# A change to a kernel

A Trainium2 kernel in Tile for eight cores. Each change is traced through the code before it is run; then its result is given, and at the end why.

## The inputs

From the reference program:

~~~python
D_MODEL = 2048
BATCH = 1
SEQ = 256
DEPTH = 2
CHUNK = 64
EPS = 1e-6
N_EVEN = (DEPTH + 1) // 2
N_ODD = DEPTH // 2
GMLP_BLOCK = 128
A_HEADS = 8
A_HEAD_DIM = D_MODEL // 2 // A_HEADS
D_A = A_HEADS * A_HEAD_DIM
POOL_WINDOWS = (2, 4, 8, 16)
B_GROUPS = len(POOL_WINDOWS)
B_GROUP_DIM = D_MODEL // 2 // B_GROUPS
D_B = B_GROUPS * B_GROUP_DIM
C_HEADS = 16
Q_LORA = 512
KV_LORA = 512
NOPE_DIM = 128
ROPE_DIM = 64
V_DIM = 128
ROPE_THETA = 10000.0
Q_BLOCK = 128
D_FF = -(-8 * D_MODEL // (3 * 256)) * 256
kernel_name = "hybrid_gmlp_pool_mla_stream_trunk"
_drawn_inputs = setup_float32
def setup_float32(seed: int = 0) -> dict:
    key = jax.random.key(0)
    ks = jax.random.split(key, 24)
    f32 = jnp.float32
    def w(k, shape, fan_in):
        return jax.random.normal(k, shape, f32) * (fan_in ** -0.5)
    def gain(k, shape):
        return 1.0 + 0.05 * jax.random.normal(k, shape, f32)
    return {
        'x': jax.random.normal(ks[0], (BATCH, SEQ, D_MODEL), f32),
        'g_mix': gain(ks[1], (DEPTH, D_MODEL)),
        'g_ffn': gain(ks[2], (DEPTH, D_MODEL)),
        'g_final': gain(ks[3], (D_MODEL,)),
        'w_in_ab': w(ks[4], (N_EVEN, D_MODEL, 2 * D_A + D_B), D_MODEL),
        'g_v': gain(ks[5], (N_EVEN, D_A)),
        'w_s': w(ks[6], (N_EVEN, A_HEADS, GMLP_BLOCK, GMLP_BLOCK), GMLP_BLOCK),
        'b_s': 1.0 + 0.1 * jax.random.normal(ks[7], (N_EVEN, A_HEADS, GMLP_BLOCK), f32),
        'w_pool': w(ks[8], (N_EVEN, B_GROUPS, B_GROUP_DIM, B_GROUP_DIM), B_GROUP_DIM),
        'pool_scale': 1.0 + 0.1 * jax.random.normal(ks[9], (N_EVEN, D_B), f32),
        'w_out_ab': w(ks[10], (N_EVEN, D_A + D_B, D_MODEL), D_A + D_B),
        'w_in_c': w(ks[11], (N_ODD, D_MODEL, Q_LORA + KV_LORA + ROPE_DIM), D_MODEL),
        'g_cq': gain(ks[12], (N_ODD, Q_LORA)),
        'g_ckv': gain(ks[13], (N_ODD, KV_LORA)),
        'w_uq': w(ks[14], (N_ODD, Q_LORA, C_HEADS * (NOPE_DIM + ROPE_DIM)), Q_LORA),
        'w_ukv': w(ks[15], (N_ODD, KV_LORA, C_HEADS * (NOPE_DIM + V_DIM)), KV_LORA),
        'w_out_c': w(ks[16], (N_ODD, C_HEADS * V_DIM, D_MODEL), C_HEADS * V_DIM),
        'w_gate': w(ks[17], (DEPTH, D_MODEL, D_FF), D_MODEL),
        'w_up': w(ks[18], (DEPTH, D_MODEL, D_FF), D_MODEL),
        'w_down': w(ks[19], (DEPTH, D_FF, D_MODEL), D_FF),
    }
def setup_float32(seed=0):
    import zlib
    import numpy as np
    out = dict(_drawn_inputs(seed))
    spreads = {}
    factors = {'g_v': 3.106, 'g_cq': 8.0, 'g_ckv': 6.845}
    for name, (base, spread) in spreads.items():
        noise = np.random.default_rng([zlib.crc32(name.encode()), seed]).standard_normal(out[name].shape)
        drawn = base * np.exp(spread * noise) if base else spread * noise
        out[name] = __import__('jax').numpy.asarray(drawn.astype(out[name].dtype))
    for name, factor in factors.items():
        out[name] = (out[name] * factor).astype(out[name].dtype)
    return out
def setup_inputs():
    return {k: jnp.asarray(v).astype(jnp.bfloat16) for k, v in setup_float32(0).items()}
~~~

## The kernel

This version passes the check below. Lines that stand in the diff are not repeated here, as marked.

~~~python
import numpy as np
from contextlib import ExitStack
from concourse import mybir
import concourse.bass as bass
BF = mybir.dt.bfloat16
HF = mybir.dt.float16
F32 = mybir.dt.float32
# ... lines 8 to 21 stand in the diff
        "w_s": (None, A8, None, None),
        "b_s": (None, A8, None),
        "w_pool": (None, ("core_a", "core_b"), None, "hbm"),
        "pool_scale": (None, A8),
        "w_out_ab": (None, None, A8),
        "w_uq": (None, None, A8),
        "w_ukv": (None, None, A8),
        "w_out_c": (None, None, A8),
        "w_gate": (None, None, A8),
        "w_up": (None, None, A8),
        "w_down": (None, None, A8),
# ... lines 33 to 39 stand in the diff
            cnt = min(tt + 1, win)
            b[max(0, tt - win + 1):tt + 1, tt] = 1.0 / cnt
            b[tt, tt] -= 1.0
        out[g, :, 0:256] = b[0:128, :]
        out[g, :, 256:384] = b[128:256, 128:256]
    return out
def rope_table():
    pos = np.arange(256, dtype=np.float32)
    inv = (10000.0 ** (-np.arange(0, 64, 2, dtype=np.float32) / 64)).astype(np.float32)
    ang = inv[:, None] * pos[None, :]
    c, s = np.cos(ang), np.sin(ang)
    cos = np.concatenate([c, c, c, c], 0)
    sin = np.concatenate([-s, s, -s, s], 0)
    return np.stack([cos, sin], 1).astype(np.float32)
def kernel(tc, ins, outs):
    nc = tc.nc
    out = outs[0]
    ET = mybir.EngineType
    es = ExitStack()
    with es:
        W = es.enter_context(tc.sbuf_pool(name="w", bufs=1))
        C = es.enter_context(tc.sbuf_pool(name="c", bufs=1))
        T = es.enter_context(tc.sbuf_pool(name="t", bufs=2))
        P = es.enter_context(tc.psum_pool(name="p", bufs=1))
        es.enter_context(tc.manual_schedule(engines={ET.PE, ET.SP, ET.Pool, ET.DVE, ET.Activation}))
        band_d = nc.inline_tensor(band_table().reshape(4 * 128, 384), name="bandtab")
        rope_d = nc.inline_tensor(rope_table().reshape(128, 512), name="ropetab")
# ... lines 67 to 155 stand in the diff
        indm = C.tile([128, 128], BF, name="indm")
        nc.vector.memset(indm[:], 0.0)
        nc.vector.memset(indm[0:1, 0:64], 1.0)
        stats = []
        for i in range(2):
            st = C.tile([128, 256], F32, name=f"stat{i}")
            nc.gpsimd.memset(st[:], 0.0)
            stats.append(st)
        stats = [stats[i % 2] for i in range(5)]
        qr = [C.tile([128, 256], HF, name=f"qr{h}") for h in range(2)]
# ... lines 166 to 172 stand in the diff
        xb = [C.tile([128, 8, 256], HF, name=f"xb{j}", tag=f"xb{j}") for j in range(2)]
        xc = xa
        at = C.tile([128, 4, 256], HF, name="at_tail")
        ap_ = [C.tile([128, 8, 256], HF, name=f"act{i}") for i in range(5)]
        ya = ap_[0:2]
        cbuf = ap_[2]
        vst = C.tile([128, 8, 2], F32, name="vst")
        fst = [C.tile([128, 8, 1], F32, name=f"fst{b}") for b in range(2)]
        cur = {}
        def open_cc(n, shared):
            cm = tc.collective(replica_groups=GROUPS, shared_outs=shared, sems=n)
            cur["cm"] = cm
            cur["cc"] = cm.__enter__()
            cur["i"] = 0
        def close_cc():
            cur["cm"].__exit__(None, None, None)
        def ag(dst, src, pat="R p f -> S p R f", **kw):
            cc = cur["cc"]
            s = cc.sems[cur["i"]]
            cur["i"] += 1
            n = cc.remote_dma_broadcast_einops(dst, src, remote_sem=s, repeat=pat, **kw)
            cc.wait_inc(s, n, acquire=[dst])
        STAT = "R p f -> S (R p) f"
        def mm(o, l, r, st, sp):
            nc.tensor.matmul(o, l, r, start=st, stop=sp, skip_group_check=True)
        epst = C.tile([128, 1], F32, name="epst")
        nc.vector.memset(epst[:], EPS)
        def rsqrt(o, ms, scale=1.0):
            nc.scalar.activation(o, ms, ACTF.Sqrt, bias=epst[:, 0:1], scale=scale)
            nc.vector.reciprocal(o, o)
        def sumsq_row(sqs, nm):
            ps = sm("ss_" + nm)
# ... lines 205 to 218 stand in the diff
                xg = T.tile([128, 256], HF, name="xg_" + nm, tag="xg")
            res = C.tile([128, 256], F32, name="res_" + nm, tag="res", bufs=4)
            nc.vector.tensor_add(res[:], ps, res_old)
            if want_g:
                nc.vector.tensor_scalar_mul(xg[:], res[:], gf[:, gcol_next:gcol_next + 1])
            return res, xg
        def sq_of(res, nm):
# ... lines 226 to 268 stand in the diff
        vsq = C.tile([128, 2, 128], F32, name="vsq", tag="sE")
        zt = C.tile([128, 2, 256], HF, name="zt", tag="sG")
        for b in range(2):
            nc.scalar.activation(vt[:, b, :], pzv[b][:, 256:384], ACTF.Gelu_apprx_tanh, scale=rsc[:, b:b + 1])
            nc.scalar.activation(vsq[:, b, :], vt[:, b, :], ACTF.Square, accum_out=vss[:, b:b + 1])
# ... lines 274 to 281 stand in the diff
            mm(pd[c][:, 0:256], zt[:, 0, c * 128:c * 128 + 128], band[:, 0:256], True, False)
            mm(pd[c][:, 128:256], zt[:, 1, c * 128:c * 128 + 128], band[:, 256:384], False, True)
            nc.vector.tensor_copy(dt_[:, c, :], pd[c][:, 0:256])
        py = gup("py")
# ... lines 286 to 293 stand in the diff
        nc.scalar.activation(ut[:], u1[:], ACTF.Gelu_apprx_tanh)
        vs2 = C.tile([128, 2], F32, name="vs2")
        rsv = C.tile([128, 2], F32, name="rsv")
        nc.vector.reduce_sum(vs2[:], vst[:].rearrange("p r b -> p b r"), axis=AX.X)
        rsqrt(rsv[:], vs2[:], 1.0 / 1024)
        pmix = gup("pmix")
        for b in range(2):
            nc.vector.tensor_scalar_mul(vh_[:, b, :], vt[:, b, :], rsv[:, b:b + 1])
            mm(pmix[:, b * 128:b * 128 + 128], vh_[:, b, :], wst[:], True, True)
# ... lines 303 to 321 stand in the diff
                sq.append(sq_of(res[:], f"{nm}{j}"))
            return rr, sq
        def send_stat(sq, stat, nm):
# ... lines 325 to 341 stand in the diff
                    if i == 5:
                        mm(p[:, 0:256], wmix[:, kt, :], x2[j][:, r, :], j == 0 and r == 0, last)
                    else:
                        mm(p[:, 0:256], wg[:, kt, i * 128:i * 128 + 128], x2[j][:, r, :], j == 0 and r == 0, last)
                        mm(p[:, 256:512], wu[:, kt, i * 128:i * 128 + 128], x2[j][:, r, :], False, last)
            def finish(i, rs):
                p = pairs[i]
                if i == 5:
                    tt = T.tile([128, 256], F32, name=f"tt{nm}", tag="tt", bufs=1)
                    nc.vector.tensor_mul(tt[:], p[:, 0:256], rs[:])
                    uu = T.tile([64, 256], F32, name=f"uu{nm}", tag="uu", bufs=1)
                    nc.scalar.copy(uu[:], tt[64:128, :])
                    sg = T.tile([64, 256], F32, name=f"sgt{nm}", tag="sgt", bufs=1)
                    nc.scalar.activation(sg[:], tt[0:64, :], ACTF.Silu)
                    ta = T.tile([64, 256], HF, name=f"ta{nm}", tag="ta", bufs=1)
                    nc.vector.tensor_mul(ta[:], sg[:], uu[:])
                    ag(at[:], ta[:], "R (p q) f -> S (R p) q f", sizes={"q": 4})
                else:
                    tg = T.tile([128, 2, 256], HF, name=f"tg{nm}{i}", tag="tg", bufs=2)
                    nc.vector.tensor_mul(tg[:], p[:].rearrange("p (a t) -> p a t", a=2), rs[:].unsqueeze(1).to_broadcast([128, 2, 256]))
                    sg = T.tile([128, 256], HF, name=f"sg{nm}{i}", tag="sg", bufs=2)
                    nc.scalar.activation(sg[:], tg[:, 0, :], ACTF.Silu)
# ... lines 364 to 393 stand in the diff
        load_wd(1, wd1)
        w_qq = W.tile([128, 2, 4, 128], BF, name="w_qq", tag="wmix")
        w_qr, w_qs = w_qq[:, 0], w_qq[:, 1]
        uqh = w_uq[:].rearrange("p k (h n) -> p k h n", h=2)
        for h in range(2):
            nc.vector.tensor_copy(w_qr[:, :, h * 64:h * 64 + 64], uqh[:, :, h, 128:192])
            nc.vector.tensor_copy(w_qs[:, :, h * 64:h * 64 + 32], uqh[:, :, h, 160:192])
            nc.vector.tensor_copy(w_qs[:, :, h * 64 + 32:h * 64 + 64], uqh[:, :, h, 128:160])
        nc.vector.tensor_copy(w_kr[:, :, 64:96], w_kr[:, :, 32:64])
        nc.vector.tensor_copy(w_kr[:, :, 96:128], w_kr[:, :, 0:32])
        send_stat(sq2, stats[2], "2")
        pc = acc("pc")
        pk = gup("pkr")
        for j in range(2):
            for r in range(8):
# ... lines 409 to 438 stand in the diff
        pqr = gup("pqr")
        for h in range(2):
            for k in range(4):
                mm(pqk[h][:, 0:256], w_uq[:, k, 192 * h:192 * h + 128], cbuf[:, k, :], k == 0, k == 3)
            for k in range(4):
                mm(pqk[h][:, 256:512], w_ukv[:, k, 256 * h:256 * h + 128], cbuf[:, 4 + k, :], False, k == 3)
            if h == 0:
                for k in range(4):
# ... lines 447 to 459 stand in the diff
                vv = w_ukv[:, k, :].rearrange("p (h n) -> p h n", h=2)[:, :, 128:256]
                mm(pv[b][:, 0:256], cbuf[:, 4 + k, b * 128:b * 128 + 128], vv, k == 0, k == 3)
# ... lines 462 to 480 stand in the diff
                nk = 128 * (qb + 1)
                o0 = 256 * qb
                s = pS[h][:, o0:o0 + nk]
                qs = slice(qb * 128, qb * 128 + 128)
                mm(s, qn[h][:, qs], kn[h][:, 0:nk], qb == 0, False)
                mm(s, qr[h][:, qs], kr[:, 0:nk], False, False)
                mm(pS[h][:, o0 + nk - 64:o0 + nk], indm[:], negt[:], False, True)
        ptile = [C.tile([128, 3, 128], HF, name=f"ptile{h}") for h in range(2)]
        mx = C.tile([128, 4], F32, name="mx")
        nm_ = C.tile([128, 4], F32, name="nmx")
        ssum = C.tile([128, 4], F32, name="ssum")
        rinv = C.tile([128, 4], F32, name="rinv")
        pts = [None, None]
        for h in range(2):
            for qb in range(2):
                nk = 128 * (qb + 1)
                i = 2 * h + qb
# ... lines 498 to 505 stand in the diff
            for k in range(3):
                nc.tensor.transpose(pT[:, 128 * k:128 * k + 128], ptile[h][:, k, :], eyeh[:])
            pts[h] = C.tile([128, 384], HF, name=f"pts{h}")
            nc.vector.tensor_copy(pts[h][:], pT[:, 0:384])
            po = acc(f"po{h}")
            vh = slice(128 * h, 128 * h + 128)
            mm(po[:, 0:256], vb[:, 0, vh], pts[h][:, 0:256], True, False)
            mm(po[:, 128:256], vb[:, 1, vh], pts[h][:, 256:384], False, True)
            ob = C.tile([128, 256], HF, name=f"ob{h}")
# ... lines 515 to 522 stand in the diff
        for j in range(2):
            nc.gpsimd.tensor_copy(rhi[:, j, :], rx3[j][:])
            nc.gpsimd.tensor_tensor(rlo[:, j, :], rx3[j][:], rhi[:, j, :], ALU.subtract)
        pf = [acc(f"pf{b}") for b in range(2)]
        for b in range(2):
            tb = slice(b * 128, b * 128 + 128)
            n = 0
            for j in range(2):
                for part in (rhi, rlo):
                    mm(pf[b][:, j * 128:j * 128 + 128], part[:, j, tb], eyeb[:], n == 0, False)
                    n += 1
            for n, (kt, r) in enumerate(at_l):
                mm(pf[b][:, 0:256], r[:, tb], wd1[:, kt, :], False, n == 43)
            xo = T.tile([128, 256], HF, name=f"xo{b}", tag="xg")
            fss = C.tile([128, 1], F32, name=f"fss{b}")
            fsq = T.tile([128, 256], F32, name=f"fsq{b}", tag="tt", bufs=1)
            nc.vector.tensor_mul(xo[:], pf[b][:, 0:256], gfin[:])
            ag(xa[b][:], xo[:])
            nc.scalar.activation(fsq[:], pf[b][:, 0:256], ACTF.Square, accum_out=fss[:])
            ag(fst[b][:], fss[:])
            frs = C.tile([128, 1], F32, name=f"frs{b}")
# ... lines 544 to 549 stand in the diff
~~~

## The check

Each version is built for the chip and then run in the instruction-level simulator with its race detector on. The run must end, and the outputs must be finite and agree with the reference within bounds. A version can fail by a data race, a semaphore race, a deadlock, NaN or inf, wrong values, a read of memory that it has not written, or a refusal by the build. The simulator fills memory that was never written with NaN and refuses most reads of bytes that still belong to an earlier tile. Tile gives a tile its slot at its first write; tiles of one tag take their slots in the order in which the code first writes them, while other ready work may be reordered; a deadlock over slots is found when the kernel is built.

## Change 1, to the kernel above

~~~diff
--- before.py
+++ after.py
@@ -8,14 +8,13 @@
 ALU = mybir.AluOpType
 ACTF = mybir.ActivationFunctionType
 AX = mybir.AxisListType
+BACKLOG = 2.6
 A8 = ("core_a", "core_b", "hbm")
 GROUPS = [list(range(8))]
 EPS = 1e-6
 WINDOWS = (2, 4, 8, 16)
 def input_shard_spec():
     return {
-        "x": (None, None, A8),
-        "g_mix": (None, A8),
         "g_ffn": (None, A8),
         "g_final": (A8,),
         "g_v": (None, A8),
@@ -33,7 +32,7 @@
     }
 def band_table():
     t = np.arange(256)
-    out = np.zeros((4, 128, 384), np.float32)
+    out = np.zeros((4, 128, 384), np.float16)
     for g, win in enumerate(WINDOWS):
         b = np.zeros((256, 256), np.float32)
         for tt in t:
@@ -67,89 +66,114 @@
         eye_d = nc.inline_tensor(np.eye(128, dtype=np.float32), name="eyetab")
         pid = nc.sync.partition_id()
         vpid = nc.vector.partition_id()
-        def acc(nm):
-            return P.tile([128, 512], F32, name=nm, tag="acc", bufs=3)
-        def gup(nm):
-            return P.tile([128, 512], F32, name=nm, tag="gu", bufs=3)
+        def gup(nm, dt=F32):
+            return P.tile([128, 512 if dt == F32 else 1024], dt, name=nm, tag="gu", bufs=6)
+        acc = gup
         def sm(nm, dt=F32):
             return P.tile([128, 512 if dt == F32 else 1024], dt, name=nm, tag="sm", bufs=2)
-        xin = C.tile([128, 2, 256], BF, name="xin")
-        nc.sync.dma_start(out=xin[:], in_=ins["x"][0].rearrange("(b p) f -> p b f", p=128))
+        SYNC = mybir.DependencyInfo(mybir.DependencyClass.Sync, mybir.DependencyReason.DATA)
+        queue = []
+        def ld(o, i, cost):
+            d = nc.sync.dma_start(out=o, in_=i)
+            queue.append((d, cost))
+            total = 0.0
+            for prev, c in reversed(queue):
+                total += c
+                if total > BACKLOG:
+                    if prev is not d:
+                        tc.add_manual_dep(d.ins, prev.ins.name, SYNC)
+                    break
+            return d
+        w8 = W.tile([128, 16, 256], BF, name="xinw", tag="w_oc")
+        xin = w8[:].rearrange("p k n -> p (k n)").rearrange("p (b f) -> p b f", b=2)
+        for b in range(2):
+            ld(xin[:, b, :], ins["x"][0, b * 128:b * 128 + 128, :], 1.45)
         eye = C.tile([128, 128], F32, name="eye")
         eyeb = C.tile([128, 128], BF, name="eyeb")
-        gb = C.tile([128, 20], BF, name="gb")
-        gf = C.tile([128, 20], F32, name="gf")
+        gr = C.tile([32, 128], BF, name="gr")
+        gf = C.tile([128, 32], F32, name="gf")
+        apid = nc.scalar.partition_id()
         nc.scalar.dma_start(out=eye[:], in_=eye_d[:, :])
-        nc.scalar.dma_start(out=gb[:, 0:4].rearrange("p (l j) -> p l j", l=2), in_=ins["g_mix"].rearrange("l (j p) -> p l j", p=128))
-        nc.scalar.dma_start(out=gb[:, 4:8].rearrange("p (l j) -> p l j", l=2), in_=ins["g_ffn"].rearrange("l (j p) -> p l j", p=128))
-        nc.scalar.dma_start(out=gb[:, 8:9], in_=ins["g_v"].rearrange("o p -> p o"))
-        nc.scalar.dma_start(out=gb[:, 9:10], in_=ins["pool_scale"].rearrange("o p -> p o"))
-        nc.scalar.dma_start(out=gb[:, 10:14], in_=ins["g_cq"].rearrange("o (k p) -> p (o k)", p=128))
-        nc.scalar.dma_start(out=gb[:, 14:18], in_=ins["g_ckv"].rearrange("o (k p) -> p (o k)", p=128))
+        nc.scalar.dma_start(out=gr[0:16, :], in_=ins["g_mix"][0].rearrange("(j p) -> j p", p=128))
+        nc.scalar.dma_start(out=gr[16:18, :], in_=ins["g_mix"][1, bass.ds(apid * 256, 256)].rearrange("(j p) -> j p", p=128))
+        nc.scalar.dma_start(out=gr[18:22, :], in_=ins["g_ffn"][:, :].rearrange("l (j p) -> (l j) p", p=128))
+        nc.scalar.dma_start(out=gr[22:23, :], in_=ins["g_v"][:, :])
+        nc.scalar.dma_start(out=gr[23:24, :], in_=ins["pool_scale"][:, :])
+        nc.scalar.dma_start(out=gr[24:28, :], in_=ins["g_cq"][0].rearrange("(k p) -> k p", p=128))
+        nc.scalar.dma_start(out=gr[28:32, :], in_=ins["g_ckv"][0].rearrange("(k p) -> k p", p=128))
+        G_MIX1, G_FFN, G_V, G_POOL, G_C = 16, 18, 22, 23, 24
         ws_in = C.tile([128, 128], BF, name="ws_in")
         nc.scalar.dma_start(out=ws_in[:], in_=ins["w_s"][0, 0])
         bsb = C.tile([128, 128], BF, name="bsb")
         nc.scalar.dma_start(out=bsb[:], in_=ins["b_s"][0, 0:1, :].to_broadcast([128, 128]))
-        gfin = C.tile([128, 256], BF, name="gfin")
-        nc.scalar.dma_start(out=gfin[:], in_=ins["g_final"][:].unsqueeze(0).to_broadcast([128, 256]))
+        band = C.tile([128, 384], HF, name="band")
+        nc.scalar.dma_start(out=band[:], in_=band_d[bass.ds((apid // 2) * 128, 128), :])
         wp = C.tile([128, 2, 128], BF, name="wp")
         nc.scalar.dma_start(out=wp[:], in_=ins["w_pool"][0, 0].rearrange("(k p) n -> p k n", p=128))
-        ropet = C.tile([128, 2, 256], F32, name="ropet")
-        nc.scalar.dma_start(out=ropet[:].rearrange("p a t -> p (a t)"), in_=rope_d[:, :])
         s1 = W.tile([128, 24 * 512], BF, name="s1", tag="s1")
         w_in = s1[:, 0:8192].rearrange("p (k n) -> p k n", k=16)
         w_oab = s1[:, 8192:12288].rearrange("p (k n) -> p k n", k=16)
         winab = ins["w_in_ab"][0].rearrange("(k p) n -> p k n", p=128)
-        for kk in range(0, 16, 8):
-            nc.sync.dma_start(out=w_in[:, kk:kk + 8, 0:256], in_=winab[:, kk:kk + 8, bass.ds(2048 + (pid // 2) * 256, 256)])
-            nc.sync.dma_start(out=w_in[:, kk:kk + 8, 256:384], in_=winab[:, kk:kk + 8, bass.ds(1024 + pid * 128, 128)])
-        for kk in range(0, 16, 8):
-            nc.sync.dma_start(out=w_in[:, kk:kk + 8, 384:512], in_=winab[:, kk:kk + 8, bass.ds(pid * 128, 128)])
-        bandf = W.tile([128, 384], F32, name="bandf", tag="w_c")
-        nc.sync.dma_start(out=bandf[:], in_=band_d[bass.ds((pid // 2) * 128, 128), :])
-        nc.sync.dma_start(out=w_oab, in_=ins["w_out_ab"][0].rearrange("(k p) n -> p k n", p=128))
+        for kk in range(0, 16, 4):
+            ld(w_in[:, kk:kk + 4, 0:256], winab[:, kk:kk + 4, bass.ds(2048 + (pid // 2) * 256, 256)], 0.8)
+            ld(w_in[:, kk:kk + 4, 256:384], winab[:, kk:kk + 4, bass.ds(1024 + pid * 128, 128)], 0.75)
+        for kk in range(0, 16, 4):
+            ld(w_in[:, kk:kk + 4, 384:512], winab[:, kk:kk + 4, bass.ds(pid * 128, 128)], 0.75)
+        xown = C.tile([128, 2, 256], BF, name="xown")
+        ld(xown[:], ins["x"][0, :, bass.ds(pid * 256, 256)].rearrange("(b p) f -> p b f", p=128), 0.3)
+        oab4 = ins["w_out_ab"][0].rearrange("(k p) n -> p k n", p=128)
+        for kk in (8, 12, 0, 4):
+            ld(w_oab[:, kk:kk + 4, :], oab4[:, kk:kk + 4, :], 0.8)
         def load_gu(layer):
             wg = W.tile([128, 16, 704], BF, name=f"wg{layer}", tag="wg")
             wu = W.tile([128, 16, 704], BF, name=f"wu{layer}", tag="wu")
             g4 = ins["w_gate"][layer].rearrange("(k p) n -> p k n", p=128)
             u4 = ins["w_up"][layer].rearrange("(k p) n -> p k n", p=128)
-            for kk in range(0, 16, 8):
-                nc.sync.dma_start(out=wg[:, kk:kk + 8, :], in_=g4[:, kk:kk + 8, :])
-                nc.sync.dma_start(out=wu[:, kk:kk + 8, :], in_=u4[:, kk:kk + 8, :])
+            for j in range(2):
+                for r in range(8):
+                    kt = 2 * r + j
+                    ld(wg[:, kt, :], g4[:, kt, :], 0.55)
+                    ld(wu[:, kt, :], u4[:, kt, :], 0.55)
             return wg, wu
         def load_wd(layer, wd):
             src = ins["w_down"][layer].rearrange("(r f) n -> r f n", r=8)
+            for i in range(5):
+                for h in range(2):
+                    ld(wd[:, 4 + 8 * i + 4 * h:8 + 8 * i + 4 * h, :], src[4 * h:4 * h + 4, 128 * i:128 * i + 128, :].rearrange("r p n -> p r n"), 0.8)
             for r in range(8):
-                nc.sync.dma_start(out=wd[16 * r:16 * r + 16, 0:4, :], in_=src[r, 640:704, :].rearrange("(p q) n -> p q n", q=4))
-            for i in range(5):
-                nc.sync.dma_start(out=wd[:, 4 + 8 * i:12 + 8 * i, :], in_=src[:, 128 * i:128 * i + 128, :].rearrange("r p n -> p r n"))
+                ld(wd[16 * r:16 * r + 16, 0:4, :], src[r, 640:704, :].rearrange("(p q) n -> p q n", q=4), 0.2)
         wg0, wu0 = load_gu(0)
         wd0 = W.tile([128, 44, 256], BF, name="wd0")
         load_wd(0, wd0)
-        w_c = W.tile([128, 16, 128], BF, name="w_c", tag="w_c")
+        w_c = W.tile([128, 16, 128], BF, name="w_c")
         w_kr = W.tile([128, 16, 128], BF, name="w_kr")
         winc = ins["w_in_c"][0].rearrange("(k p) n -> p k n", p=128)
-        nc.sync.dma_start(out=w_c[:], in_=winc[:, :, bass.ds(pid * 128, 128)])
-        nc.sync.dma_start(out=w_kr[:, :, 0:64], in_=winc[:, :, 1024:1088])
+        for kk in range(0, 16, 8):
+            ld(w_c[:, kk:kk + 8, :], winc[:, kk:kk + 8, bass.ds(pid * 128, 128)], 0.8)
+            ld(w_kr[:, kk:kk + 8, 0:64], winc[:, kk:kk + 8, 1024:1088], 0.7)
         w_uq = W.tile([128, 4, 384], BF, name="w_uq")
-        nc.sync.dma_start(out=w_uq[:], in_=ins["w_uq"][0].rearrange("(k p) n -> p k n", p=128))
+        ld(w_uq[:], ins["w_uq"][0].rearrange("(k p) n -> p k n", p=128), 1.2)
         w_ukv = W.tile([128, 4, 512], BF, name="w_ukv")
-        nc.sync.dma_start(out=w_ukv[:], in_=ins["w_ukv"][0].rearrange("(k p) n -> p k n", p=128))
-        w_oc = W.tile([128, 16, 256], BF, name="w_oc")
-        nc.sync.dma_start(out=w_oc[:], in_=ins["w_out_c"][0].rearrange("(k p) n -> p k n", p=128))
+        ld(w_ukv[:], ins["w_ukv"][0].rearrange("(k p) n -> p k n", p=128), 1.5)
+        ropet = C.tile([128, 2, 256], F32, name="ropet")
+        ld(ropet[:].rearrange("p a t -> p (a t)"), rope_d[:, :], 0.8)
+        gfin = C.tile([128, 256], BF, name="gfin")
+        ld(gfin[:], ins["g_final"][:].unsqueeze(0).to_broadcast([128, 256]), 0.2)
         nc.vector.tensor_copy(eyeb[:], eye[:])
-        nc.vector.tensor_copy(gf[:, 0:18], gb[:, 0:18])
+        pgr = sm("pgr", BF)
+        nc.tensor.transpose(pgr[:, 0:32], gr[:], eyeb[0:32, 0:32])
+        nc.vector.tensor_copy(gf[:], pgr[:, 0:32])
+        onesf = C.tile([128, 128], F32, name="onesf")
+        nc.vector.memset(onesf[:], 1.0)
         onesb = C.tile([128, 128], BF, name="onesb")
         nc.vector.memset(onesb[:], 1.0)
-        onesD = C.tile([128, 128], F32, name="onesD")
+        onesD = C.tile([128, 1], F32, name="onesD")
         nc.vector.memset(onesD[:], 1.0 / 2048)
-        indq = C.tile([128, 128], F32, name="indq")
-        indk = C.tile([128, 128], F32, name="indk")
-        nc.vector.memset(indk[:], 0.0)
-        nc.vector.memset(indk[0:8, :], 1.0 / 512)
-        nc.vector.memset(indk[0:4, :], 0.0)
-        nc.vector.memset(indq[:], 0.0)
-        nc.vector.memset(indq[0:4, :], 1.0 / 512)
+        indc = C.tile([128, 2], F32, name="indc")
+        nc.vector.memset(indc[:], 0.0)
+        nc.vector.memset(indc[0:8, 1:2], 1.0 / 512)
+        nc.vector.memset(indc[0:4, 1:2], 0.0)
+        nc.vector.memset(indc[0:4, 0:1], 1.0 / 512)
         negt = C.tile([128, 64], BF, name="negt")
         nc.vector.memset(negt[:], 0.0)
         nc.vector.memset(negt[0:1, :], -1.0e30)
@@ -166,7 +190,7 @@
         for h in range(2):
             nc.gpsimd.memset(qr[h][:], 0.0)
         gsel = C.tile([128, 1], F32, name="gsel")
-        nc.vector.tensor_copy(gsel[:], gf[:, bass.ds(vpid + 10, 1)])
+        nc.vector.tensor_copy(gsel[:], gf[:, bass.ds(vpid + G_C, 1)])
         eyeh = C.tile([128, 128], HF, name="eyeh")
         nc.vector.tensor_copy(eyeh[:], eye[:])
         xa = [C.tile([128, 8, 256], HF, name=f"xa{j}") for j in range(2)]
@@ -205,14 +229,28 @@
             for j, s in enumerate(sqs):
                 mm(ps[:, 0:256], onesb[:], s, j == 0, j == len(sqs) - 1)
             row = T.tile([1, 256], F32, name="row_" + nm, tag="row")
-            nc.scalar.copy(row[:], ps[0:1, 0:256])
+            nc.vector.tensor_copy(row[:], ps[0:1, 0:256])
             return row
-        def rs_row(stat, ones, nm):
-            ps = sm("rs_" + nm)
-            mm(ps[:, 0:256], ones[:], stat[:], True, True)
-            rs = C.tile([128, 256], F32, name="rsr_" + nm, tag="rsr", bufs=3)
-            rsqrt(rs[:], ps[:, 0:256])
+        def col_ms(stat, rhs, n, nm):
+            ps = sm("col_" + nm)
+            for b in range(2):
+                for i in range(n):
+                    mm(ps[:, 2 * i + b:2 * i + b + 1], stat[:, b * 128:b * 128 + 128], rhs[:, i:i + 1], b == 0 and i == 0, b == 1 and i == n - 1)
+            return ps
+        def bcast_row(col, nm):
+            dg = T.tile([128, 2, 128], F32, name="dg_" + nm, tag="dg", bufs=1)
+            pr = sm("row_" + nm)
+            for b in range(2):
+                nc.vector.tensor_scalar_mul(dg[:, b, :], eye[:], col[:, b:b + 1])
+                mm(pr[:, b * 128:b * 128 + 128], onesf[:], dg[:, b, :], b == 0, b == 1)
+            rs = C.tile([128, 256], F32, name="rsr_" + nm, tag="rsr", bufs=2)
+            nc.scalar.copy(rs[:], pr[:, 0:256])
             return rs
+        def rs_row(stat, nm):
+            ps = col_ms(stat, onesD, 1, nm)
+            rc = C.tile([128, 2], F32, name="rc_" + nm)
+            rsqrt(rc[:], ps[:, 0:2])
+            return bcast_row(rc, nm)
         def new_x(ps, res_old, gcol_next, nm, want_g=True):
             xg = None
             if want_g:
@@ -226,43 +264,31 @@
             sq = T.tile([128, 256], BF, name="sq_" + nm, tag="sq", bufs=4)
             nc.scalar.activation(sq[:], res, ACTF.Square)
             return sq
-        open_cc(22, [t[:] for t in (*xa, *xb, at, *ap_, vst, stats[0], stats[1])])
-        ptr = sm("xtr", BF)
-        res0 = C.tile([128, 2, 256], F32, name="res0", tag="sA")
-        for j in range(2):
-            for b in range(2):
-                nc.tensor.transpose(ptr[:, j * 256 + b * 128:j * 256 + b * 128 + 128], xin[:, b, j * 128:j * 128 + 128], eyeb[:])
-        sqs = []
-        for j in range(2):
-            xg = T.tile([128, 256], HF, name=f"xg_0{j}", tag="xg")
-            nc.vector.tensor_scalar_mul(xg[:], ptr[:, j * 256:j * 256 + 256], gf[:, j:j + 1])
-            ag(xa[j][:], xg[:])
-        for j in range(2):
-            nc.scalar.copy(res0[:, j, :], ptr[:, j * 256:j * 256 + 256])
-            sqs.append(sq_of(res0[:, j, :], f"0{j}"))
-        row = sumsq_row([s[:] for s in sqs], "0")
-        ag(stats[0][0:8, :], row[:], STAT)
+        open_cc(19, [t[:] for t in (*xa, *xb, at, *ap_, vst, stats[0], stats[1])])
+        xss = C.tile([128, 2], F32, name="xss")
+        sqx = W.tile([128, 2048], BF, name="sqx", tag="wmix")
+        for b in range(2):
+            nc.scalar.activation(sqx[:], xin[:, b, :], ACTF.Square, accum_out=xss[:, b:b + 1])
+        for q in range(4):
+            ptx = gup(f"ptx{q}", BF)
+            for k in range(4):
+                for b in range(2):
+                    kt = 4 * q + k
+                    nc.tensor.transpose(ptx[:, k * 256 + b * 128:k * 256 + b * 128 + 128], xin[:, b, kt * 128:kt * 128 + 128], eyeb[:])
+            for k in range(4):
+                kt = 4 * q + k
+                nc.vector.tensor_scalar_mul(xa[kt % 2][:, kt // 2, :], ptx[:, k * 256:k * 256 + 256], gf[:, kt:kt + 1])
+        rsc = C.tile([128, 2], F32, name="rsc")
+        rsqrt(rsc[:], xss[:], 1.0 / 2048)
         pws = sm("wst", BF)
         nc.tensor.transpose(pws[:, 0:128], ws_in[:], eyeb[:])
         wst = C.tile([128, 128], BF, name="wst")
         nc.vector.tensor_copy(wst[:], pws[:, 0:128])
         nc.vector.memset(wst[64:128, 0:64], 0.0)
-        band = C.tile([128, 384], HF, name="band")
-        nc.vector.tensor_copy(band[:], bandf[:])
-        def kts(x2):
-            for j in range(2):
-                for r in range(8):
-                    yield 2 * r + j, x2[j][:, r, :]
         pzv = [gup(f"pzv{b}") for b in range(2)]
-        for n, (kt, xt) in enumerate(kts(xa)):
+        for kt in range(16):
             for b in range(2):
-                mm(pzv[b][:, 0:384], xt[:, b * 128:b * 128 + 128], w_in[:, kt, 0:384], n == 0, n == 15)
-        rsr = rs_row(stats[0], onesD, "0")
-        pcol = sm("pcol")
-        for b in range(2):
-            mm(pcol[:, b:b + 1], stats[0][:, b * 128:b * 128 + 128], onesD[:, 0:1], True, True)
-        rsc = C.tile([128, 2], F32, name="rsc")
-        rsqrt(rsc[:], pcol[:, 0:2])
+                mm(pzv[b][:, 0:384], xa[kt % 2][:, kt // 2, b * 128:b * 128 + 128], w_in[:, kt, 0:384], kt == 0, kt == 15)
         vt = C.tile([128, 2, 128], F32, name="vt")
         vh_ = C.tile([128, 2, 128], HF, name="vh_")
         vss = C.tile([128, 2], F32, name="vss")
@@ -274,8 +300,14 @@
             nc.vector.tensor_scalar_mul(zt[:, b, :], pzv[b][:, 0:256], rsc[:, b:b + 1])
         ag(vst[:], vss[:])
         pu = acc("pu")
-        for n, (kt, xt) in enumerate(kts(xa)):
-            mm(pu[:, 0:256], w_in[:, kt, 384:512], xt, n == 0, n == 15)
+        for kt in range(16):
+            mm(pu[:, 0:256], w_in[:, kt, 384:512], xa[kt % 2][:, kt // 2, :], kt == 0, kt == 15)
+        rsr = bcast_row(rsc, "0")
+        ptr = sm("xtr", BF)
+        res0 = C.tile([128, 2, 256], F32, name="res0", tag="sA")
+        for j in range(2):
+            for b in range(2):
+                nc.tensor.transpose(ptr[:, j * 256 + b * 128:j * 256 + b * 128 + 128], xown[:, b, j * 128:j * 128 + 128], eyeb[:])
         pd = [acc(f"pd{c}") for c in range(2)]
         dt_ = C.tile([128, 2, 256], HF, name="dt", tag="sH")
         for c in range(2):
@@ -286,8 +318,9 @@
         for c in range(2):
             mm(py[:, 0:256], wp[:, c, :], dt_[:, c, :], c == 0, c == 1)
         yt = C.tile([128, 256], HF, name="yt")
-        nc.vector.tensor_scalar_mul(yt[:], py[:, 0:256], gf[:, 9:10])
+        nc.vector.tensor_scalar_mul(yt[:], py[:, 0:256], gf[:, G_POOL:G_POOL + 1])
         ag(ya[1][:], yt[:])
+        nc.vector.tensor_copy(res0[:].rearrange("p j t -> p (j t)"), ptr[:, 0:512])
         u1 = C.tile([128, 256], F32, name="u1", tag="sB")
         ut = C.tile([128, 256], F32, name="ut", tag="sC")
         nc.vector.tensor_mul(u1[:], pu[:, 0:256], rsr[:])
@@ -303,19 +336,19 @@
         mg = C.tile([128, 2, 128], F32, name="mg", tag="sD")
         atile = C.tile([128, 256], HF, name="atile")
         for b in range(2):
-            nc.vector.scalar_tensor_tensor(mg[:, b, :], pmix[:, b * 128:b * 128 + 128], gf[:, 8:9], bsb[:], ALU.mult, ALU.add)
+            nc.vector.scalar_tensor_tensor(mg[:, b, :], pmix[:, b * 128:b * 128 + 128], gf[:, G_V:G_V + 1], bsb[:], ALU.mult, ALU.add)
         nc.vector.tensor_mul(atile[:], mg[:].rearrange("p b t -> p (b t)"), ut[:])
         ag(ya[0][:], atile[:])
-        def project(tiles, res_old, gcol, dst, stat, nm):
+        def project(last, early, res_old, gcol, dst, nm):
             pm = [acc(f"pm{nm}{j}") for j in range(2)]
-            first, last = tiles
+            early = early or []
             for j in range(2):
-                for n, (w, r) in enumerate(first):
+                for n, (w, r) in enumerate(early):
                     mm(pm[j][:, 0:256], w[:, j * 128:j * 128 + 128], r, n == 0, False)
             rr, sq = [], []
             for j in range(2):
                 for n, (w, r) in enumerate(last):
-                    mm(pm[j][:, 0:256], w[:, j * 128:j * 128 + 128], r, False, n == len(last) - 1)
+                    mm(pm[j][:, 0:256], w[:, j * 128:j * 128 + 128], r, n == 0 and not early, n == len(last) - 1)
                 res, xg = new_x(pm[j][:, 0:256], res_old[j], gcol + j, f"{nm}{j}")
                 ag(dst[j][:], xg[:])
                 rr.append(res)
@@ -325,17 +358,16 @@
             row = sumsq_row([s[:] for s in sq], nm)
             ag(stat[0:8, :], row[:], STAT)
         rx1, sq1 = project(
-            ([(w_oab[:, 8 + r, :], ya[1][:, r, :]) for r in range(8)], [(w_oab[:, r, :], ya[0][:, r, :]) for r in range(8)]),
-            [res0[:, j, :] for j in range(2)], 4, xb, stats[1], "1")
+            [(w_oab[:, r, :], ya[0][:, r, :]) for r in range(8)], [(w_oab[:, 8 + r, :], ya[1][:, r, :]) for r in range(8)],
+            [res0[:, j, :] for j in range(2)], G_FFN, xb, "1")
         def ffn_up(layer, wg, wu, x2, sq, stat, nm):
             wmix = W.tile([128, 16, 128], BF, name=f"wmix{layer}", tag="wmix")
-            nc.vector.tensor_copy(wmix[:, :, 0:64], wg[:, :, 640:704])
-            nc.vector.tensor_copy(wmix[:, :, 64:128], wu[:, :, 640:704])
-            pairs = {}
+            pairs = [gup(f"pg{nm}{i}") for i in range(6)]
             def half(i, j):
-                if i not in pairs:
-                    pairs[i] = gup(f"pg{nm}{i}")
                 p = pairs[i]
+                if i == 5:
+                    for src, c in ((wg, 0), (wu, 64)):
+                        nc.vector.tensor_copy(wmix[:, j:16:2, c:c + 64], src[:, j:16:2, 640:704])
                 for r in range(8):
                     kt = 2 * r + j
                     last = j == 1 and r == 7
@@ -364,30 +396,21 @@
                     ta = T.tile([128, 256], HF, name=f"a{nm}{i}", tag="a", bufs=2)
                     nc.vector.tensor_mul(ta[:], sg[:], tg[:, 1, :])
                     ag(ap_[i][:], ta[:])
-            half(5, 0)
-            half(0, 0)
-            send_stat(sq, stat, nm)
-            half(5, 1)
-            rs = rs_row(stat, onesD, nm)
-            finish(5, rs)
-            half(0, 1)
-            finish(0, rs)
-            for i in range(1, 5):
+            for i in range(6):
                 half(i, 0)
+                if i == 1:
+                    send_stat(sq, stat, nm)
+            rs = rs_row(stat, nm)
+            for i in range(6):
                 half(i, 1)
                 finish(i, rs)
         ffn_up(0, wg0, wu0, xb, sq1, stats[1], "f0")
-        def act_tiles():
-            for q in range(4):
-                yield q, at[:, q, :]
-            for i in range(5):
-                for r in range(8):
-                    yield 4 + 8 * i + r, ap_[i][:, r, :]
-        at_l = list(act_tiles())
-        rx2, sq2 = project(
-            ([], [(wd0[:, kt, :], r) for kt, r in at_l]) if False else
-            ([(wd0[:, kt, :], r) for kt, r in at_l[:12]], [(wd0[:, kt, :], r) for kt, r in at_l[12:]]),
-            [r[:] for r in rx1], 2, xc, stats[2], "2")
+        at_l = [(4 + 8 * i + r, ap_[i][:, r, :]) for i in range(5) for r in range(8)] + [(q, at[:, q, :]) for q in range(4)]
+        rx2, sq2 = project([(wd0[:, kt, :], r) for kt, r in at_l], None, [r[:] for r in rx1], G_MIX1, xc, "2")
+        w_oc = W.tile([128, 16, 256], BF, name="w_oc", tag="w_oc")
+        oc4 = ins["w_out_c"][0].rearrange("(k p) n -> p k n", p=128)
+        for kk in range(0, 16, 4):
+            ld(w_oc[:, kk:kk + 4, :], oc4[:, kk:kk + 4, :], 0.8)
         wg1, wu1 = load_gu(1)
         s1b = W.tile([128, 24 * 512], BF, name="s1b", tag="s1")
         wd1 = s1b[:, 0:44 * 256].rearrange("p (k n) -> p k n", k=44)
@@ -409,30 +432,30 @@
                 mm(pc[:, 0:256], w_c[:, 2 * r + j, :], xc[j][:, r, :], j == 0 and r == 0, j == 1 and r == 7)
             for r in range(8):
                 mm(pk[:, 0:256], w_kr[:, 2 * r + j, :], xc[j][:, r, :], j == 0 and r == 0, j == 1 and r == 7)
-        rs2 = rs_row(stats[2], onesD, "2")
-        ct = C.tile([128, 256], F32, name="ct")
         ctb = C.tile([128, 256], HF, name="ctb")
-        nc.vector.tensor_mul(ct[:], pc[:, 0:256], rs2[:])
-        nc.vector.tensor_scalar_mul(ctb[:], ct[:], gsel[:, 0:1])
+        nc.vector.tensor_scalar_mul(ctb[:], pc[:, 0:256], gsel[:, 0:1])
+        sqc = sq_of(pc[:, 0:256], "c")
         close_cc()
         open_cc(17, [t[:] for t in (stats[3], *xa, stats[4], at, *ap_, *xb, *fst)])
         ag(cbuf[:], ctb[:])
-        sqc = sq_of(ct[:], "c")
         send_stat([sqc], stats[3], "c")
+        pms2 = col_ms(stats[2], onesD, 1, "2")
+        rc2 = C.tile([128, 2], F32, name="rc2")
+        e2 = C.tile([128, 2], F32, name="e2")
+        nc.vector.tensor_scalar(e2[:], pms2[:, 0:2], EPS, EPS, ALU.add, ALU.mult)
+        rsqrt(rc2[:], pms2[:, 0:2])
+        rs2 = bcast_row(rc2, "2")
         tcs = C.tile([128, 2, 256], F32, name="tcs", tag="sA")
-        for a in range(2):
-            nc.vector.tensor_mul(tcs[:, a, :], ropet[:, a, :], rs2[:])
         kt1 = C.tile([64, 256], F32, name="kt1", tag="sB")
         kt2 = C.tile([64, 256], F32, name="kt2", tag="sC")
         kr = C.tile([128, 256], HF, name="kr")
+        for a in range(2):
+            nc.vector.tensor_mul(tcs[:, a, :], ropet[:, a, :], rs2[:])
         nc.vector.tensor_mul(kt1[:], pk[0:64, 0:256], tcs[0:64, 0, :])
         nc.vector.tensor_mul(kt2[:], pk[64:128, 0:256], tcs[64:128, 1, :])
         nc.vector.tensor_add(kr[0:64, :], kt1[:], kt2[:])
         nc.vector.tensor_add(kr[64:128, :], kt1[:], kt2[:])
-        def up(ps, wfn, base):
-            for k in range(4):
-                mm(ps, wfn(k), cbuf[:, base + k, :], k == 0, k == 3)
-        pqn, pkn = [None, None], [None, None]
+        SM = 192 ** -0.5
         qn = [C.tile([128, 256], HF, name=f"qn{h}") for h in range(2)]
         kn = [C.tile([128, 256], HF, name=f"kn{h}") for h in range(2)]
         pqk = [gup(f"pqk{h}") for h in range(2)]
@@ -447,13 +470,16 @@
                     mm(pqr[:, 0:256], w_qr[:, k, :], cbuf[:, k, :], k == 0, k == 3)
                 for k in range(4):
                     mm(pqr[:, 256:512], w_qs[:, k, :], cbuf[:, k, :], False, k == 3)
-                rsq = rs_row(stats[3], indq, "q")
-                rsk = rs_row(stats[3], indk, "k")
-                pkc = sm("pkc")
-                for b in range(2):
-                    mm(pkc[:, b:b + 1], stats[3][:, b * 128:b * 128 + 128], indk[:, 0:1], True, True)
-                rskc = C.tile([128, 2], F32, name="rskc")
-                rsqrt(rskc[:], pkc[:, 0:2])
+        pms = col_ms(stats[3], indc, 2, "c")
+        rsn = C.tile([128, 4], F32, name="rsn")
+        for i in range(2):
+            nc.vector.tensor_add(rsn[:, 2 * i:2 * i + 2], pms[:, 2 * i:2 * i + 2], e2[:])
+        nc.scalar.activation(rsn[:], rsn[:], ACTF.Sqrt)
+        nc.vector.reciprocal(rsn[:], rsn[:])
+        qsc = C.tile([128, 2, 2], F32, name="qsc")
+        nc.vector.tensor_scalar_mul(qsc[:, 0, :], rsn[:, 0:2], SM)
+        nc.vector.tensor_scalar_mul(qsc[:, 1, :], rsn[:, 0:2], -SM)
+        rsk = bcast_row(rsn[:, 2:4], "k")
         pv = [acc(f"pv{b}") for b in range(2)]
         for b in range(2):
             for k in range(4):
@@ -462,19 +488,17 @@
         vb = C.tile([128, 2, 256], HF, name="vb")
         q1 = C.tile([128, 256], F32, name="q1", tag="sD")
         q2 = C.tile([128, 256], F32, name="q2", tag="sE")
-        q3 = C.tile([128, 256], F32, name="q3", tag="sF")
-        nc.vector.tensor_mul(qn[0][:], pqk[0][:, 0:256], rsq[:])
-        nc.vector.tensor_mul(kn[0][:], pqk[0][:, 256:512], rsk[:])
+        nc.scalar.copy(qn[0][:], pqk[0][:, 0:256])
         nc.vector.tensor_mul(q1[:], pqr[:, 0:256], ropet[:, 0, :])
         nc.vector.tensor_mul(q2[:], pqr[:, 256:512], ropet[:, 1, :])
-        nc.vector.tensor_add(q3[:], q1[:], q2[:])
         for h in range(2):
-            nc.vector.tensor_mul(qr[h][64 * h:64 * h + 64, :], q3[64 * h:64 * h + 64, :], rsq[64 * h:64 * h + 64, :])
-        nc.vector.tensor_mul(qn[1][:], pqk[1][:, 0:256], rsq[:])
+            hs = slice(64 * h, 64 * h + 64)
+            nc.vector.tensor_add(qr[h][hs, :], q1[hs, :], q2[hs, :])
+        nc.vector.tensor_mul(kn[0][:], pqk[0][:, 256:512], rsk[:])
+        nc.scalar.copy(qn[1][:], pqk[1][:, 0:256])
         nc.vector.tensor_mul(kn[1][:], pqk[1][:, 256:512], rsk[:])
         for b in range(2):
-            nc.scalar.activation(vb[:, b, :], pv[b][:, 0:256], ACTF.Copy, scale=rskc[:, b:b + 1])
-        SM = 192 ** -0.5
+            nc.scalar.activation(vb[:, b, :], pv[b][:, 0:256], ACTF.Copy, scale=rsn[:, 2 + b:3 + b])
         pS = [gup(f"pS{h}") for h in range(2)]
         for h in range(2):
             for qb in range(2):
@@ -498,8 +522,8 @@
                 s = pS[h][:, 256 * qb:256 * qb + nk]
                 pt = ptile[h][:, qb:2 * qb + 1, :].rearrange("p a t -> p (a t)")
                 nc.vector.reduce_max(mx[:, i:i + 1], s, axis=AX.X)
-                nc.vector.tensor_scalar_mul(nm_[:, i:i + 1], mx[:, i:i + 1], -SM)
-                nc.scalar.activation(pt, s, ACTF.Exp, bias=nm_[:, i:i + 1], scale=SM, accum_out=ssum[:, i:i + 1])
+                nc.vector.tensor_mul(nm_[:, i:i + 1], mx[:, i:i + 1], qsc[:, 1, qb:qb + 1])
+                nc.scalar.activation(pt, s, ACTF.Exp, bias=nm_[:, i:i + 1], scale=qsc[:, 0, qb:qb + 1], accum_out=ssum[:, i:i + 1])
                 nc.vector.reciprocal(rinv[:, i:i + 1], ssum[:, i:i + 1])
                 nc.vector.tensor_scalar_mul(pt, pt, rinv[:, i:i + 1])
             pT = sm(f"pT{h}", HF)
@@ -515,8 +539,8 @@
             nc.scalar.copy(ob[:], po[:, 0:256])
             ag(ya[h][:], ob[:])
         rx3, sq3 = project(
-            ([(w_oc[:, 2 * r, :], ya[0][:, r, :]) for r in range(8)], [(w_oc[:, 2 * r + 1, :], ya[1][:, r, :]) for r in range(8)]),
-            [r[:] for r in rx2], 6, xb, stats[4], "3")
+            [(w_oc[:, 2 * r + 1, :], ya[1][:, r, :]) for r in range(8)], [(w_oc[:, 2 * r, :], ya[0][:, r, :]) for r in range(8)],
+            [r[:] for r in rx2], G_FFN + 2, xb, "3")
         ffn_up(1, wg1, wu1, xb, sq3, stats[4], "f1")
         rhi = C.tile([128, 2, 256], BF, name="rhi", tag="sG")
         rlo = C.tile([128, 2, 256], BF, name="rlo", tag="sH")
@@ -544,6 +568,9 @@
             nc.vector.reduce_sum(frs[:], fst[b][:].rearrange("p r o -> p (r o)"), axis=AX.X)
             rsqrt(frs[:], frs[:], 1.0 / 2048)
             yo = C.tile([128, 2048], BF, name=f"yo{b}", tag=f"xb{b}")
-            nc.vector.tensor_scalar_mul(yo[:], xa[b][:].rearrange("p r f -> p (r f)"), frs[:])
-            nc.sync.dma_start(out=out[0, b * 128:b * 128 + 128, :], in_=yo[:])
+            xaf = xa[b][:].rearrange("p r f -> p (r f)")
+            nc.vector.tensor_scalar_mul(yo[:, 0:1024], xaf[:, 0:1024], frs[:])
+            nc.sync.dma_start(out=out[0, b * 128:b * 128 + 128, 0:1024], in_=yo[:, 0:1024])
+            nc.scalar.activation(yo[:, 1024:2048], xaf[:, 1024:2048], ACTF.Copy, scale=frs[:, 0:1])
+            nc.scalar.dma_start(out=out[0, b * 128:b * 128 + 128, 1024:2048], in_=yo[:, 1024:2048])
         close_cc()
~~~

### Trace

1. Inventory, in diff order.
 - Spec: `x` and `g_mix` leave it, so both arrive whole. `band_table` becomes fp16.
 - PSUM: tag "acc" goes, "gu" has 6 slots, "sm" has 2.
 - `ld` adds Sync edges between SP loads.
 - `xin` sits in W tag "w_oc"; `gr`/`gf` have 32 gain columns; `band` loads directly.
 - Loads are split; `w_oc` loads later; `xown` is new.
 - `onesD` is [128,1]; `indc`, `onesf`, `col_ms`, `bcast_row` are new.
 - The first two gathers of x and the stat "0" gather go; `xa` is filled locally; sems 22 to 19.
 - `project`, `ffn_up` and `at_l` are reordered.
 - C layer: normalisation deferred through `e2`, `rsn`, `qsc`; `stats[2]` is read after the second `open_cc`.
 - Output is split between DVE and ACT.

2. Gains. `gr` rows: 0:16 g_mix[0] (2048/128=16), 16:18 the 256-wide slice at `apid*256`, 18:22 g_ffn (2 layers by 2), 22 g_v, 23 pool_scale, 24:28 and 28:32 the two 512s. All 32 rows are written. `transpose(pgr[:, 0:32], gr[:], eyeb[0:32, 0:32])` takes [32,128] to [128,32], bf16 in and out. Users: `G_FFN+j` = 18,19; `G_FFN + 2` = 20,21; `G_MIX1` = 16,17; `vpid + G_C` = 24..31, core 0 first cq block and core 4 first ckv block. These agree with the old columns 4, 6, 2 and 10.

3. x path. `xin` is 2*2048*2 = 8192 bytes, equal to [128,16,256] bf16. Trip q=0: `ptx0` takes 8 transposes of 128 columns, 1024 bf16 = 2 KiB, one bank. k=0: `xa[0][:, 0, :]` with `gf[:,0:1]`; kt=7: `xa[1][:, 3, :]`; kt=15: `xa[1][:, 7, :]`. The old order was kt=2r+j in `x2[j][:, r]`, identical. `xss` sums all 2048 squares per token, and `rsqrt(rsc, xss, 1/2048)` gives the same norm. The residual comes from `xown`, columns `pid*256`, transposed to `ptr` j*256+b*128 and copied raw: the unscaled x, as before.

4. PSUM slots. 6+2 banks = 8. First writes on "gu": ptx0..3, pzv0, pzv1, then pu takes ptx0's slot, pd0, pd1 and py take ptx1..3, pmix pzv0, pm10 pzv1, pm11 pd0. Each old tile's readers (`xa` copies, `zt`/`vt`, the `dt_` copy) come earlier than the new writer's needs. Is there a cycle in `ffn_up`, which holds six at once? pm tiles are drained by `new_x` before, and `finish(i)` needs `rs` and `half(i,1)`, the latter already in a held bank. Later: pc, pk, pqk0, pqr, pqk1, pv0 fill six; pv1 needs pc, read by `ctb` and `sqc`; pS0 needs pk, read by `kt1`/`kt2`, all independent of pv1. On "sm", pgr, wst, row_0, xtr follow; xtr's reader `res0` copy precedes ss_1. col_2, row_2, col_c, row_k are each consumed at once. No cycle of slots appears.

5. In-order engines in `ffn_up`. At i=1 `send_stat` puts the ss matmul on PE and the row copy on DVE before the i=5 copies into `wmix`. PE `half(5,0)` waits for those copies, which wait only for earlier DVE work and `wg`. `rs_row` waits for peers' rows, which each peer sends at i=1. `half(5,1)`'s copies use `j:16:2`, 8 kts each, so both parities of `wmix` are written before their reads. Every path advances.

6. Start flags. `col_ms` sets start only at b=0,i=0. PSUM: the Trainium skill says first_mm clears the whole bank's bits over the written quadrants and a later matmul overwrites where its column's bit is clear. Columns 2i+b are distinct, so the four columns (0,2,1,3 in issue order) hold single products. `bcast_row` does likewise with 0:128 and 128:256; ones times diag(col) gives col[n] on every partition.

7. Algebra of the deferred norm. Exact: c·rs2/sqrt(mean(c²)rs2²+eps) = c/sqrt(mean(c²)+eps(ms2+eps)). `e2 = (pms2+EPS)*EPS` matches. `rsn[:, 0:2]` uses indc column 0 (rows 0:4, cq), `rsn[:, 2:4]` rows 4:8. Queries are partitions of `s`, so `qsc[:, 0, qb:qb+1]` = rsn·SM is per query block; the bias uses `mx * -SM*rsn`. k gets `rsk` along the free axis, v gets `rsn[:, 2+b]`. `kr` keeps rs2 through `tcs`, and unscaled rope-q is scaled in Exp. The mask −1e30 times a positive scale stays finite. fp16 `ctb` and `qn` are gains near 8 times trunk rms, far under 65504.

8. Does `col_ms(stats[2])` after the second `open_cc` race with `stats[4]`, the same tile (`stats[i % 2]`)? Its first data was acquired by the `ag` in `send_stat(sq2, ...)` before `close_cc`. A peer sends `stats[4]` after project "3", which needs every core's `ya`. This core's `ya` follows Exp, which uses `qsc` from `rsn`, from `e2`, from the read. The chain is closed by `nc.vector.tensor_add(rsn..., e2[:])`.

9. `xa` is written by DVE inside the first collective though listed shared. The first remote write there is `xc`. A peer reaches it after receiving activations that follow from this core's `ya[0]`, and so from `pu`, after all DVE writes and PE reads. `cbuf`=`ap_[2]` is overwritten remotely right after the reopening; `ctb` needs both `xc` halves from each core, the second sent after both pm2 accumulations read `ap_`. Ordered. How `open_cc` treats shared tiles inside is not printed.

10. Semaphores. First collective now: vst, ya1, ya0, xb 2, stat, ffn 6, xc 2, stat = 15, within 19 (before: 18 within 22). Second: cbuf, stat, ya 2, xb 2, stat, 6, xa 2, fst 2 = 17 exactly, each its own.

11. `ld`. Each edge is from the new load to an older load on SP. First trip: 1.45, no edge; second: 1.45+1.45=2.9 > 2.6, so d waits for load 0. `w_oc` loads wait for `xin`'s last transposes and precede `wg1` in order; nothing before `wg1` needs a later load. Edges point backwards in program order, so no cycle. The `reason` argument is absent; whether it has a default is not shown.

12. Space and tags. `sqx` is 4096 bytes in "wmix", as large as `wmix`. Added: `onesf` 512, `xown` 1024, `dg` 1024; removed: `xin`, `ct`, `q3`, one `rsr`, `indq`/`indk`, about 5 KiB. Net smaller.

13. Orders elsewhere. `project` keeps (last, early) pairing: `w_oab[8+r]` with `ya[1]` early; `w_oc[2r]` with `ya[0]` early. `early` empty gives start at n=0. `at_l` has 40+4=44 entries, so `n == 43` still stops; `at` kts 0..3 fit `load_wd`. `yo` halves 0:1024 and 1024:2048 are both written before their own DMAs.

14. Forecast: a pass is likelier. The riskiest access is the read of `stats[2]` inside the second collective, closed by the dependence of `ya` on `e2`. What remains is the builder's treatment of `add_manual_dep` and of local access to shared tiles.

Verdict before the run: it passes the check (chance of passing: 76 in 100).

### Result

The version passed the check.

## Why change 1 passed

A near version deadlocked:

~~~text
concourse.bass_interp.DeadlockException: Deadlock detected!
Tile sqx_275 (needed by I-276, InstActivation from kernel.py::271) is waiting for a slot of tag 'w_c' of pool 'w' (bufs=1); all of that tag's slots are held by w_c_209.
Tile w_oc_868 (needed by I-869, InstDMACopy from kernel.py::77) is waiting for a slot of tag 'w_oc' (without tag= or offset=, a tile's tag is its name) of pool 'w' (bufs=1); all of that tag's slots are held by xinw_112.
If the tiles on a line above must be live at the same time, raise bufs= for their tag or give some of them another tag.
[cut]
~~~

From that version to this one:

~~~diff
--- before.py
+++ after.py
@@ -267,5 +267,5 @@
         open_cc(19, [t[:] for t in (*xa, *xb, at, *ap_, vst, stats[0], stats[1])])
         xss = C.tile([128, 2], F32, name="xss")
-        sqx = W.tile([128, 2048], BF, name="sqx", tag="w_c")
+        sqx = W.tile([128, 2048], BF, name="sqx", tag="wmix")
         for b in range(2):
             nc.scalar.activation(sqx[:], xin[:, b, :], ACTF.Square, accum_out=xss[:, b:b + 1])
~~~

The easiest place to break was the throwaway square of x: `sqx = W.tile([128, 2048], BF, name="sqx", tag="wmix")`. Tile gives a slot at first write, and tiles of one tag are first written in code order. In "wmix" the order is `sqx`, `wmix0`, `w_qq`, `wmix1`, so `sqx` comes first. Only the two Square activations touch it, and no earlier tile of that tag holds the slot, so they wait for none. Its 2048·2 = 4096 bytes equal `wmix`'s 16·128·2.

The near version differs only in `tag="w_c"`. There the slot belonged to `w_c`, whose load `ld(w_c[:, kk:kk + 8, :], ...)` stands earlier in the code. The message says `sqx` waits for a slot held by `w_c_209`. That slot frees only after the `pc` matmuls, which need `xc`, which depends on earlier work using `rsc`, computed from `xss`, which the `sqx` activations write. The loop closes.

The second line of the message follows: `w_oc` waits on `xinw_112`, because `xin` is read by those same blocked activations. In this version the tile named `w_c` is alone under its tag, and `xin` is released once its transposes and activations finish, so the `w_oc` loads proceed. The rule comes from the message and Tile's slot order. Tile found the cycle while building, so the near version gave no program.

On a chip. No chip run of this version is shown, and a pass in the simulator leaves that open.

The trace in hindsight. The forecast was right. Steps 4, 5 and 11 come nearest to deciding: they walk the PSUM slots, the in-order engines and the `w_oc` loads behind `xin`. Step 12 touched the place that could break but tested only its size ("as large as `wmix`"), not the order of first writes under that tag; that order closes it.

Step 4 is false in one name: "precedes ss_1". `ffn_up` calls `send_stat(sq, stat, nm)` with "f0", so the tile is `ss_f0`; the conclusion holds. Step 5 is false in one "only": the copies into `wmix` also wait for `wu` and for the tag's earlier tile, which is `sqx` with its two Square activations in layer 0 and `w_qq` with the `pqr` matmuls in layer 1. None of these depends on the copies, so that conclusion holds too.

The sums recount: semaphores 15 of 19 and 17 of 17, and 44 entries in `at_l`.

The result settles, for the check, the open doubts in steps 9 and 11: local access to the listed shared tiles, and `add_manual_dep` without a reason.

To carry over. When a scratch tile borrows a bufs=1 tag, list that tag's tiles in order of first write. Check that no earlier one is held until work that depends on the scratch tile's own writer.
